# A change to a kernel

A Trainium2 kernel in Tile for eight cores. Each change is traced through the code before it is run; then its result is given, and at the end why.

## The inputs

From the reference program:

~~~python
D_MODEL = 1024
BATCH = 1
SEQ = 1024
DEPTH = 2
N_META = 16
CHUNK = 64
META_PAD = CHUNK - N_META
D_MIX = D_MODEL
LRU_WIDTH = D_MIX // 2
LRU_HEADS = 8
LRU_HEAD_DIM = LRU_WIDTH // LRU_HEADS
LRU_C = 8.0
CONV_WIDTH = 4
CONV_LEFT = 2
CONV_RIGHT = CONV_WIDTH - 1 - CONV_LEFT
GLA_WIDTH = D_MIX - LRU_WIDTH
GLA_HEADS = 4
GLA_DV = GLA_WIDTH // GLA_HEADS
GLA_DK = GLA_DV // 2
GLA_RANK = 16
GLA_GATE_NORM = 16.0
D_FF = 4 * D_MODEL
EPS = 1e-6
IN_WIDTHS = [LRU_WIDTH, LRU_WIDTH,
             GLA_HEADS * GLA_DK, GLA_HEADS * GLA_DK,
             GLA_WIDTH, GLA_WIDTH,
             GLA_RANK, GLA_RANK]
D_IN = int(sum(IN_WIDTHS))
IN_SPLITS = [int(s) for s in np.cumsum(IN_WIDTHS)[:-1]]
kernel_name = "bidir_hymba_rglru_gla_block"
_drawn_inputs = setup_float32
def setup_float32(seed: int = 0) -> dict:
    key = jax.random.key(0)
    ks = iter(jax.random.split(key, 40))
    nrm = lambda shape, scale: jax.random.normal(next(ks), shape, jnp.float32) * scale
    gain = lambda shape: 1.0 + nrm(shape, 0.05)
    def lam(shape):
        u = jax.random.uniform(next(ks), shape, jnp.float32, 0.9, 0.999)
        s = u ** (1.0 / LRU_C)
        return jnp.log(s) - jnp.log1p(-s)
    L = DEPTH
    return {
        "x": nrm((BATCH, SEQ, D_MODEL), 1.0),
        "meta_tokens": nrm((N_META, D_MODEL), 1.0),
        "norm_mix_pre": gain((L, D_MODEL)),
        "norm_mix_post": gain((L, D_MODEL)),
        "norm_mlp_pre": gain((L, D_MODEL)),
        "norm_mlp_post": gain((L, D_MODEL)),
        "w_in": nrm((L, D_MODEL, D_IN), D_MODEL ** -0.5),
        "conv_w": nrm((L, CONV_WIDTH, LRU_WIDTH), CONV_WIDTH ** -0.5),
        "conv_b": nrm((L, LRU_WIDTH), 0.01),
        "lru_wa_f": nrm((L, LRU_HEADS, LRU_HEAD_DIM, LRU_HEAD_DIM), LRU_HEAD_DIM ** -0.5),
        "lru_ba_f": nrm((L, LRU_WIDTH), 0.01),
        "lru_wx_f": nrm((L, LRU_HEADS, LRU_HEAD_DIM, LRU_HEAD_DIM), LRU_HEAD_DIM ** -0.5),
        "lru_bx_f": nrm((L, LRU_WIDTH), 0.01),
        "lru_lambda_f": lam((L, LRU_WIDTH)),
        "lru_wa_b": nrm((L, LRU_HEADS, LRU_HEAD_DIM, LRU_HEAD_DIM), LRU_HEAD_DIM ** -0.5),
        "lru_ba_b": nrm((L, LRU_WIDTH), 0.01),
        "lru_wx_b": nrm((L, LRU_HEADS, LRU_HEAD_DIM, LRU_HEAD_DIM), LRU_HEAD_DIM ** -0.5),
        "lru_bx_b": nrm((L, LRU_WIDTH), 0.01),
        "lru_lambda_b": lam((L, LRU_WIDTH)),
        "gla_wg_f": nrm((L, GLA_RANK, GLA_HEADS * GLA_DK), GLA_RANK ** -0.5),
        "gla_bg_f": nrm((L, GLA_HEADS * GLA_DK), 0.1),
        "gla_wg_b": nrm((L, GLA_RANK, GLA_HEADS * GLA_DK), GLA_RANK ** -0.5),
        "gla_bg_b": nrm((L, GLA_HEADS * GLA_DK), 0.1),
        "gla_head_norm": gain((L, GLA_WIDTH)),
        "w_out": nrm((L, D_MIX, D_MODEL), D_MIX ** -0.5),
        "w_mlp_up": nrm((L, D_MODEL, D_FF), D_MODEL ** -0.5),
        "w_mlp_down": nrm((L, D_FF, D_MODEL), D_FF ** -0.5),
    }
def setup_float32(seed=0):
    import zlib
    import numpy as np
    out = dict(_drawn_inputs(seed))
    spreads = {}
    factors = {'lru_ba_f': 51.006,
     'lru_bx_f': 34.426,
     'lru_ba_b': 47.313,
     'lru_bx_b': 31.446,
     'gla_bg_f': 3.101,
     'gla_bg_b': 3.131}
    for name, (base, spread) in spreads.items():
        noise = np.random.default_rng([zlib.crc32(name.encode()), seed]).standard_normal(out[name].shape)
        drawn = base * np.exp(spread * noise) if base else spread * noise
        out[name] = __import__('jax').numpy.asarray(drawn.astype(out[name].dtype))
    for name, factor in factors.items():
        out[name] = (out[name] * factor).astype(out[name].dtype)
    return out
def setup_inputs():
    return {k: jnp.asarray(v).astype(jnp.bfloat16) for k, v in setup_float32(0).items()}
~~~

## The kernel

This version passes the check below.

~~~python
import ml_dtypes
import numpy as np
import concourse.bass as bass
from concourse import mybir
from concourse.masks import make_identity
BF = mybir.dt.bfloat16
F32 = mybir.dt.float32
U8 = mybir.dt.uint8
ACT = mybir.ActivationFunctionType
ALU = mybir.AluOpType
GROUPS = [list(range(8))]
L = 2
D = 1024
T = 130
C = 65
NSLOT = 12
OUTST = 6
GATE0 = (4, 4)
GATE1 = (1, 2)
GATE2 = (16, 99)
EPS = 1e-6
COL_MASKA = 0
COL_SP = 1
COL_SN = 2
COL_HALO = 3
COL_ONEHOT = COL_HALO + 24
COL_MK = COL_ONEHOT + 64
COL_ADD = COL_MK + 64
COL_RST = COL_ADD + 8
PTW = COL_RST + 64
def input_shard_spec():
    return {}
def _pid_table():
    tab = np.zeros((8, 128, PTW), np.float32)
    for i in range(8):
        t = tab[i]
        t[:, COL_MASKA] = 0.0 if i == 0 else 1.0
        t[:64, COL_SP] = 1.0 / 16
        t[64:, COL_SP] = -1.0 / 16
        t[:, COL_SN] = -t[:, COL_SP]
        halo = np.zeros((8, 3), np.float32)
        if i > 0:
            halo[i - 1, 1:] = 1.0
        if i < 7:
            halo[i + 1, 0] = 1.0
        t[:, COL_HALO : COL_HALO + 24] = halo.reshape(-1)
        oh = np.zeros((8, 8), np.float32)
        if i > 0:
            oh[0:4, i - 1] = 1.0
        if i < 7:
            oh[4:8, 7 - (i + 1)] = 1.0
        t[:, COL_ONEHOT : COL_ONEHOT + 64] = oh.reshape(-1)
        for half in range(2):
            mk = np.zeros((8, 8), np.float32)
            add = np.zeros(8, np.float32)
            for j in range(8):
                for m in range(8):
                    if half == 0 and j < m < i:
                        mk[j, m] = 1.0
                    if half == 1 and i < m < j:
                        mk[j, m] = 1.0
                ok = j < i if half == 0 else j > i
                add[j] = 0.0 if ok else -30000.0
            t[half * 64 : half * 64 + 64, COL_MK : COL_MK + 64] = mk.reshape(-1)
            t[half * 64 : half * 64 + 64, COL_ADD : COL_ADD + 8] = add
        rst = np.ones((8, 8), np.float32)
        rst[:, 0] = 0.0
        t[:, COL_RST : COL_RST + 64] = rst.reshape(-1)
    return tab
def _sel_table():
    s = np.zeros((8, C + 16, C), ml_dtypes.bfloat16)
    for i in range(8):
        for r in range(16, C):
            s[i, r, r] = 1
        for r in range(16):
            s[i, r if i else C + r, r] = 1
    return s
def _tri_masks():
    s = np.arange(C)[:, None]
    t = np.arange(C)[None, :]
    m = np.zeros((C, 2, 128), np.uint8)
    m[:, 0, :C] = s <= t
    m[:, 1, :C] = s > t
    return m
def r_norm(q, l):
    return 16 * q + 8 * l
def r_convw(l):
    return 64 + 16 * l
def r_convb(l):
    return 96 + 4 * l
def r_lru(q, l):
    return 8 * q + 4 * l
def r_bg(l):
    return 56 + 4 * l
NR0, NR1 = 104, 64
ENG = mybir.EngineType
def kernel(tc, ins, outs):
    from contextlib import ExitStack
    with ExitStack() as es:
        es.enter_context(tc.manual_schedule(engines={ENG.PE, ENG.Activation, ENG.DVE, ENG.Pool}))
        _body(es, tc, ins, outs)
def _body(es, tc, ins, outs):
    nc = tc.nc
    V, A, G, PE = nc.vector, nc.scalar, nc.gpsimd, nc.tensor
    ptab_d = nc.inline_tensor(_pid_table(), name="ptab")
    sel_d = nc.inline_tensor(_sel_table(), name="seltab")
    tri_d = nc.inline_tensor(_tri_masks(), name="tri")
    pid = nc.sync.partition_id()
    stt = V.scalar_tensor_tensor
    cst = es.enter_context(tc.sbuf_pool(name="cst", bufs=1))
    wp = es.enter_context(tc.sbuf_pool(name="wp", bufs=NSLOT))
    act = es.enter_context(tc.sbuf_pool(name="act", bufs=1))
    pp = es.enter_context(tc.tile_pool(name="pp", bufs=3, space=bass.MemoryType.PSUM))
    pq = es.enter_context(tc.tile_pool(name="pq", bufs=2, space=bass.MemoryType.PSUM))
    def psum(dt=F32):
        if dt == F32:
            return pp.tile([128, 2, 512], F32, name="p", tag="p")
        return pp.tile([128, 2, 1024], BF, name="pb", tag="p")
    def ps1(dt=F32):
        return pq.tile([128, 512 if dt == F32 else 1024], dt, name="s" if dt == F32 else "sb", tag="s")
    def pblk(P):
        return P[:, :, 0:260].rearrange("p b (j t) -> p b j t", j=2)
    def sblk(X):
        return X.rearrange("p (b j) t -> p b j t", b=2)
    def pj(P, j):
        return P[:, j // 2, (j % 2) * T : (j % 2) * T + T]
    def mm(out, lhsT, rhs, start, stop):
        PE.matmul(out, lhsT, rhs, start=start, stop=stop, skip_group_check=True)
    def rsqrt(out, in_):
        A.activation(out, in_, ACT.Ln, bias=eps_t[:])
        A.activation(out, out, ACT.Exp, scale=-0.5)
    pt = cst.tile([128, PTW], F32, name="pt")
    sel = cst.tile([C + 16, C], BF, name="sel")
    x1t = act.tile([C, D], BF, name="x1t", tag="F1")
    x0t = act.tile([C + 16, D], BF, name="x0t", tag="F2")
    x = ins["x"]
    pid_a = nc.scalar.partition_id()
    R0 = cst.tile([64, 128], BF, name="R0")
    Rc = cst.tile([40, 128], BF, name="Rc")
    R1 = cst.tile([NR1, 128], BF, name="R1")
    Rn = cst.tile([16, 128], BF, name="Rn")
    names = ["norm_mix_pre", "norm_mix_post", "norm_mlp_pre", "norm_mlp_post"]
    A.dma_start(out=Rn[:], in_=ins[names[0]].rearrange("l (k p) -> (l k) p", p=128))
    A.dma_start(out=x0t[C : C + 16, :], in_=ins["meta_tokens"][:, :])
    nc.sync.dma_start(out=x1t[:], in_=x[0, bass.ds(pid * 130 + 49, C), :])
    A.dma_start(out=x0t[0:16, :], in_=x[0, bass.ds(((pid_a * 130 + 1008) % 1024).with_bounds(min_val=0, max_val=1008), 16), :])
    nc.sync.dma_start(out=x0t[16:C, :], in_=x[0, bass.ds(pid * 130, 49), :])
    A.dma_start(out=sel[:], in_=sel_d[bass.ds(pid_a, 1), :, :].rearrange("a p w -> (a p) w"))
    wzg = cst.tile([128, L, 8, 32], BF, name="wzg")
    wgb = cst.tile([32, L, 4, 128], BF, name="wgb")
    bd = cst.tile([128, 4, 4, 128], BF, name="bd")
    tri = cst.tile([C, 2, 128], U8, name="tri_s")
    def w3(nm, l):
        return ins[nm][l].rearrange("(k p) f -> p k f", p=128)
    ident = cst.tile([128, 128], BF, name="ident")
    make_identity(nc, ident[:])
    ones_d = cst.tile([128, 128], BF, name="ones_d")
    V.memset(ones_d[:], 1.0 / D)
    ones_v = cst.tile([128, 128], BF, name="ones_v")
    V.memset(ones_v[:], 1.0 / 128)
    one_t = cst.tile([128, 1], F32, name="one_t")
    V.memset(one_t[:], 1.0)
    tiny_t = cst.tile([128, 1], F32, name="tiny_t")
    V.memset(tiny_t[:], 1e-18)
    eps_t = cst.tile([128, 1], F32, name="eps_t")
    V.memset(eps_t[:], EPS)
    A.preload_act_table_set("natural_log_exp_and_others")
    lnq = cst.tile([128, 1], F32, name="lnq")
    V.memset(lnq[:], float(np.log(0.125)))
    seg = cst.tile([128, 4, 131], F32, name="seg")
    V.memset(seg[:], 1.0)
    V.memset(seg[:, :, 0:1], 0.0)
    V.memset(wgb[:], 0.0)
    gt = act.tile([128, 4, 131], F32, name="gt")
    V.memset(gt[:], 0.0)
    sF = act.tile([C, 2, 4, C], BF, name="sF")
    sB = act.tile([C, 2, 4, C], BF, name="sB")
    V.memset(sF[:], 0.0)
    V.memset(sB[:], 0.0)
    qz = act.tile([128, 4, T], BF, name="qz")
    V.memset(qz[:], 0.0)
    dz = act.tile([128, 8, T], F32, name="dz")
    V.memset(dz[:], 0.0)
    W = {}
    loads = []
    queue = []
    gate = [None]
    SYNC = mybir.DependencyInfo(mybir.DependencyClass.Sync, mybir.DependencyReason.DATA)
    def wload(out, in_):
        d = nc.sync.dma_start(out=out, in_=in_)
        if len(loads) >= OUTST:
            tc.add_manual_dep(d.ins, loads[-OUTST].ins.name, SYNC, reason="pace")
        if gate[0] is not None:
            tc.add_manual_dep(d.ins, gate[0].ins.name, SYNC, reason="after an exchange")
        loads.append(d)
    def load_cols(key, src, c0):
        t = wp.tile([128, 8, 512], BF, name="w", tag="w")
        for i in range(2):
            wload(t[:, 4 * i : 4 * i + 4, :], src[:, 4 * i : 4 * i + 4, c0 : c0 + 512])
        W[key] = t
    def small_loads():
        G.dma_start(out=R1[56:64, 0:64], in_=ins["gla_bg_f"].rearrange("l (h c) -> (l h) c", c=64))
        G.dma_start(out=R1[56:64, 64:128], in_=ins["gla_bg_b"].rearrange("l (h c) -> (l h) c", c=64))
        for l in range(L):
            G.dma_start(out=wgb[0:16, l, :, 0:64], in_=ins["gla_wg_f"][l].rearrange("r (h c) -> r h c", c=64))
            G.dma_start(out=wgb[16:32, l, :, 64:128], in_=ins["gla_wg_b"][l].rearrange("r (h c) -> r h c", c=64))
        G.dma_start(out=Rc[0:32, :], in_=ins["conv_w"].rearrange("l j (k p) -> (l j k) p", p=128))
        G.dma_start(out=Rc[32:40, :], in_=ins["conv_b"].rearrange("l (k p) -> (l k) p", p=128))
        for q, nm in enumerate(["lru_ba_f", "lru_bx_f", "lru_ba_b", "lru_bx_b", "lru_lambda_f", "lru_lambda_b", "gla_head_norm"]):
            G.dma_start(out=R1[8 * q : 8 * q + 8, :], in_=ins[nm].rearrange("l (k p) -> (l k) p", p=128))
    def late_loads():
        for q, nm in enumerate(names):
            G.dma_start(out=R0[16 * q : 16 * q + 16, :], in_=ins[nm].rearrange("l (k p) -> (l k) p", p=128))
        G.dma_start(out=tri[:], in_=tri_d[:, :, :])
    def bd_loads(l):
        for q, nm in enumerate(["lru_wa_f", "lru_wx_f", "lru_wa_b", "lru_wx_b"]):
            src = ins[nm][l].rearrange("(k e) i j -> e i k j", e=2)
            nc.sync.dma_start(out=bd[0:64, q, :, 0:64], in_=src[0])
            nc.sync.dma_start(out=bd[64:128, q, :, 64:128], in_=src[1])
    def q_cols(key, src, c0):
        def go():
            load_cols(key, src, c0)
        queue.append(go)
    def q_down(l, c):
        def go():
            t = wp.tile([128, 4, 1024], BF, name="w", tag="w")
            sd = ins["w_mlp_down"][l][512 * c : 512 * c + 512, :].rearrange("(k p) f -> p k f", p=128)
            for i in range(2):
                wload(t[:, 2 * i : 2 * i + 2, :], sd[:, 2 * i : 2 * i + 2, :])
            W[(l, "d", c)] = t
        queue.append(go)
    for l in range(L):
        wi, wo, wu = w3("w_in", l), w3("w_out", l), w3("w_mlp_up", l)
        for nm, c0 in (("x", 0), ("qk", 1024), ("v", 1536), ("gb", 512), ("go", 2048)):
            q_cols((l, nm), wi, c0)
        for i in range(2):
            q_cols((l, f"o{i}"), wo, 512 * i)
        for c in range(8):
            q_cols((l, "u", c), wu, 512 * c)
        for c in range(8):
            q_down(l, c)
    def issue(n, after=None):
        gate[0] = after
        for _ in range(min(n, len(queue))):
            queue.pop(0)()
        gate[0] = None
    def claim_qk(l):
        for key in "kq":
            W[l, key] = wp.tile([128, 8, 512], BF, name="w", tag="w")
            G.memset(W[l, key][:, 0, 0:1], 0.0)
    def dup_half(l, key, e, eng):
        tv = W[l, key][:].rearrange("p k (h e c) -> p k h e c", e=2, c=64)
        base = 256 * "qk".index(key)
        sv = W[l, "qk"][:, :, base : base + 256].rearrange("p k (h c) -> p k h c", c=64)
        if eng is A:
            A.activation(tv[:, :, :, e, :], sv, ACT.Copy)
        else:
            eng.tensor_copy(out=tv[:, :, :, e, :], in_=sv)
    def dup_qk(l, key):
        tv = W[l, key][:].rearrange("p k (h e c) -> p k h e c", e=2, c=64)
        base = 256 * "qk".index(key)
        sv = W[l, "qk"][:, :, base : base + 256].rearrange("p k (h c) -> p k h c", c=64)
        for e in range(2):
            V.tensor_copy(out=tv[:, :, :, e, :], in_=sv)
    small_loads()
    V.memset(bd[:], 0.0)
    issue(1)
    nc.sync.dma_start(out=wzg[:, 0], in_=w3("w_in", 0)[:, :, 2560:2592])
    issue(1)
    nc.sync.dma_start(out=pt[:], in_=ptab_d[bass.ds(pid, 1), :, :].rearrange("a p w -> (a p) w"))
    nc.sync.dma_start(out=wzg[:, 1], in_=w3("w_in", 1)[:, :, 2560:2592])
    bd_loads(0)
    h = act.tile([128, 8, T], F32, name="h")
    vec = cst.tile([128, NR0 + NR1], F32, name="vec")
    def vcol(q, l, k):
        c = r_norm(q, l) + k
        return vec[:, c : c + 1]
    vn = cst.tile([128, 16], F32, name="vn")
    pn = ps1(BF)
    PE.transpose(pn[:, 0:16], Rn[:, :], ident[0:16, 0:16])
    V.tensor_copy(vn[:], pn[:, 0:16])
    hg = act.tile([128, 8, T], BF, name="hg")
    sqn = act.tile([128, 8, T], BF, name="sqn")
    hn = act.tile([128, 8, T], BF, name="hn")
    rs = act.tile([128, T], F32, name="rs")
    Ph = ps1()
    for half in range(2):
        px = psum()
        for c in (1, 0):
            for j in range(4):
                ks = slice((half * 4 + j) * 128, (half * 4 + j + 1) * 128)
                o = pj(px, j)[:, c * C : c * C + C]
                if c:
                    mm(o, x1t[:, ks], ident[0:C, 0:C], j % 2 == 0, True)
                else:
                    mm(o, x0t[:, ks], sel[:], False, True)
        hs = slice(half * 4, half * 4 + 4)
        A.activation(sblk(h[:, hs, :]), pblk(px), ACT.Copy)
        for k in range(half * 4, half * 4 + 4):
            V.tensor_scalar(hg[:, k, :], h[:, k, :], vn[:, k : k + 1], None, ALU.mult)
    for half in range(2):
        hs = slice(half * 4, half * 4 + 4)
        A.activation(sqn[:, hs, :], h[:, hs, :], ACT.Square)
    dg1 = cst.tile([128, 16, 128], BF, name="dg")
    dg = [dg1, dg1]
    c4 = cst.tile([128, 2, L, 4], F32, name="c4")
    c4n = cst.tile([128, 2, L, 4], F32, name="c4n")
    hnh = cst.tile([128, L, 4], F32, name="hnh")
    def build_dg(l):
        for q in range(16):
            c = r_convw(l) + q
            if q % 2 and l == 0:
                A.activation(dg[l][:, q, :], ident[:], ACT.Copy, scale=vec[:, c : c + 1])
            else:
                V.tensor_scalar(dg[l][:, q, :], ident[:], vec[:, c : c + 1], None, ALU.mult)
    def param_vec():
        pv = ps1(BF)
        PE.transpose(pv[:, 0:40], Rc[:, :], ident[0:40, 0:40])
        V.tensor_copy(vec[:, 64:NR0], pv[:, 0:40])
        pv1 = ps1(BF)
        PE.transpose(pv1[:, 0:NR1], R1[:, :], ident[0:NR1, 0:NR1])
        V.tensor_copy(vec[:, NR0 : NR0 + NR1], pv1[:, 0:NR1])
    def norm_vec():
        pv = ps1(BF)
        PE.transpose(pv[:, 0:64], R0[:, :], ident[0:64, 0:64])
        A.activation(vec[:, 0:64], pv[:, 0:64], ACT.Copy)
    def param_prep():
        lam = vec[:, NR0 + 32 : NR0 + 48]
        f = "p d l k -> p (d l k)"
        sp = c4[:].rearrange(f)
        sn = c4n[:].rearrange(f)
        A.activation(sp, lam, ACT.Abs)
        A.activation(sp, sp, ACT.Exp, scale=-1.0)
        A.activation(sp, sp, ACT.Ln, bias=one_t[:])
        V.tensor_scalar(sn, lam, -1.0, 0.0, ALU.mult, ALU.max)
        V.tensor_tensor(sp, sp, sn, ALU.add)
        V.tensor_scalar(sp, sp, 4.0, None, ALU.mult)
        V.tensor_scalar(sn, sp, -1.0, None, ALU.mult)
        V.tensor_scalar(hnh[:].rearrange("p l k -> p (l k)"), vec[:, NR0 + 48 : NR0 + 56], 0.5, None, ALU.mult)
    def gather(cc, i, dst, src):
        cc.remote_dma_broadcast_einops(dst, src, remote_sem=cc.sems[i], repeat="R p f -> S p R f")
        cc.wait_inc(cc.sems[i], 16, acquire=[dst])
    def allgather(dst, src):
        with tc.collective(replica_groups=GROUPS, shared_outs=[dst], sems=1) as cc:
            cc.remote_dma_broadcast_einops(dst, src, remote_sem=cc.sems[0], repeat="R p f -> S p R f")
            cc.wait_inc(cc.sems[0], 16, acquire=[dst])
    def bias_mm(P, R, n, r0):
        for b in range(2):
            sel = ident[0:n, r0 + 2 * b : r0 + 2 * b + 2].unsqueeze(2).to_broadcast([n, 2, T])
            mm(P[:, b, 0:260], R[:, :], sel, True, False)
    def proj(P, w, rhs, korder=((0, 1, 2, 3), (4, 5, 6, 7))):
        st = [True, True]
        for ks in korder:
            for j in range(4):
                for k in ks:
                    mm(pj(P, j), w[:, k, j * 128 : j * 128 + 128], rhs[:, k, :], st[j // 2], k == korder[-1][-1])
                    st[j // 2] = False
    def bc(ap, n):
        return ap.unsqueeze(1).to_broadcast([128, n, T])
    def bc2(ap):
        return ap.unsqueeze(1).unsqueeze(1).to_broadcast([128, 2, 2, T])
    def residual(P0, P1, q, l, extra, nq, nl, stats):
        mg = act.tile([128, 8, T], BF, name="mg", tag="S1")
        Pr = ps1()
        for i, P in enumerate((P0, P1)):
            hs = slice(4 * i, 4 * i + 4)
            A.activation(sblk(sqn[:, hs, :]), pblk(P), ACT.Square)
            for j in range(4):
                k = 4 * i + j
                mm(Pr[:, 0:T], ones_d[:], sqn[:, k, :], k == 0, k == 7)
                if i == 0:
                    V.tensor_scalar(mg[:, k, :], pj(P, j), vcol(q, l, k), None, ALU.mult)
                else:
                    A.activation(mg[:, k, :], pj(P, j), ACT.Copy, scale=vcol(q, l, k))
        rp = act.tile([128, T], F32, name="rp")
        if extra is None:
            rsqrt(rp[:], Pr[:, 0:T])
        else:
            V.tensor_tensor(rp[:], Pr[:, 0:T], extra, ALU.add)
            A.activation(rp[:], rp[:], ACT.Ln)
            A.activation(rp[:], rp[:], ACT.Exp, scale=-0.5)
        tmp = act.tile([128, 8, T], F32, name="tmp", tag="F1")
        if nq is None:
            hb = act.tile([128, 8, T], BF, name="hb", tag="hn")
            for i in range(2):
                hs = slice(4 * i, 4 * i + 4)
                V.tensor_tensor(tmp[:, hs, :], mg[:, hs, :], bc(rp[:], 4), ALU.mult)
                V.tensor_tensor(hb[:, hs, :], h[:, hs, :], tmp[:, hs, :], ALU.add)
            return hb
        Ph = ps1()
        for i in range(2):
            hs = slice(4 * i, 4 * i + 4)
            V.tensor_tensor(tmp[:, hs, :], mg[:, hs, :], bc(rp[:], 4), ALU.mult)
            V.tensor_tensor(h[:, hs, :], h[:, hs, :], tmp[:, hs, :], ALU.add)
            for k in range(4 * i, 4 * i + 4):
                if i == 0:
                    A.activation(hg[:, k, :], h[:, k, :], ACT.Copy, scale=vcol(nq, nl, k))
                else:
                    V.tensor_scalar(hg[:, k, :], h[:, k, :], vcol(nq, nl, k), None, ALU.mult)
        for i in range(2):
            hs = slice(4 * i, 4 * i + 4)
            A.activation(sqn[:, hs, :], h[:, hs, :], ACT.Square)
        if nq == 0:
            dup_qk(nl, "k")
            dup_qk(nl, "q")
        return Ph
    def stats_mm(Ph):
        for k in range(8):
            mm(Ph[:, 0:T], ones_d[:], sqn[:, k, :], k == 0, k == 7)
    def mixer(l, Ph):
        eg = act.tile([128, 8, 12], BF, name="eg")
        tg = act.tile([128, 8, 4], F32, name="tg")
        gg = act.tile([128, 8, 512], BF, name="gg", tag="gg")
        lg = act.tile([128, 8, 16], F32, name="lg")
        with tc.collective(replica_groups=GROUPS, shared_outs=[eg[:], tg[:], gg[:], lg[:]], sems=4) as cc:
            return mixer_body(l, Ph, cc, eg, tg, gg, lg)
    def mixer_body(l, Ph, cc, eg, tg, gg, lg):
        Pz = ps1()
        Px = psum()
        for k in range(4):
            for j in range(4):
                mm(pj(Px, j), W[l, "x"][:, k, j * 128 : j * 128 + 128], hg[:, k, :], k == 0 and j % 2 == 0, False)
        stats_mm(Ph)
        rsqrt(rs[:], Ph[:, 0:T])
        for k in range(8):
            mm(Pz[0:32, 0:T], wzg[:, l, k, :], hg[:, k, :], k == 0, k == 7)
        for j in range(4):
            for k in range(4, 8):
                mm(pj(Px, j), W[l, "x"][:, k, j * 128 : j * 128 + 128], hg[:, k, :], False, k == 7)
        zg = act.tile([32, T], BF, name="zg")
        xb = act.tile([128, 4, T + 3], BF, name="xb")
        edge = act.tile([128, 12], BF, name="edge")
        e3 = edge[:].rearrange("p (j e) -> p j e", e=3)
        V.tensor_tensor(zg[:], Pz[0:32, 0:T], rs[0:32, :], ALU.mult)
        V.tensor_tensor(sblk(xb[:, :, 2 : 2 + T]), pblk(Px), bc2(rs[:]), ALU.mult)
        V.tensor_copy(e3[:, :, 0:1], xb[:, :, 2:3])
        V.tensor_copy(e3[:, :, 1:3], xb[:, :, T : T + 2])
        if l == 0:
            claim_qk(0)
        gather(cc, 0, eg[:], edge[:])
        if l == 0:
            late_loads()
            issue(1)
            dup_half(0, "k", 0, A)
        V.tensor_tensor(hn[:, 0:4], hg[:, 0:4], bc(rs[:], 4), ALU.mult)
        V.tensor_tensor(hn[:, 4:8], hg[:, 4:8], bc(rs[:], 4), ALU.mult)
        if l == 0:
            dup_half(0, "k", 1, V)
            param_vec()
        Pg = psum()
        bias_mm(Pg, R1, NR1, r_bg(l))
        for hd in range(4):
            mm(pj(Pg, hd), wgb[:, l, hd, :], zg[:], False, True)
        t1 = act.tile([128, 4, T], F32, name="t1", tag="F2")
        A.activation(sblk(t1[:]), pblk(Pg), ACT.Abs)
        A.activation(t1[:], t1[:], ACT.Exp, scale=-1.0)
        A.activation(t1[:], t1[:], ACT.Ln, bias=one_t[:])
        stt(sblk(gt[0:64, :, 0:T]), pblk(Pg)[0:64], 0.0, sblk(t1[0:64]), ALU.min, ALU.subtract)
        stt(sblk(gt[64:128, :, 1 : T + 1]), pblk(Pg)[64:128], 0.0, sblk(t1[64:128]), ALU.min, ALU.subtract)
        cum = act.tile([128, 4, 131], F32, name="cum")
        ff = "p h t -> p (h t)"
        V.tensor_tensor_scan(cum[:].rearrange(ff), seg[:].rearrange(ff), gt[:].rearrange(ff), 0.0, ALU.mult, ALU.add)
        tot = act.tile([128, 4], F32, name="tot")
        V.tensor_copy(tot[:].unsqueeze(2), cum[:, :, 130:131])
        if l == 0:
            build_dg(0)
            param_prep()
        A.preload_act_table_set("exp_and_others")
        ep = act.tile([128, 12, 8], F32, name="ep")
        g0 = G.tensor_tensor(out=ep[:].rearrange("p (j e) r -> p r j e", e=3), in0=eg[:].rearrange("p r (j e) -> p r j e", e=3), in1=pt[:, COL_HALO : COL_HALO + 24].rearrange("p (r e) -> p r e", e=3).unsqueeze(2).to_broadcast([128, 8, 4, 3]), op=ALU.mult)
        G.tensor_tensor(out=ep[:, :, 0:4], in0=ep[:, :, 0:4], in1=ep[:, :, 4:8], op=ALU.add)
        G.tensor_tensor(out=ep[:, :, 0:2], in0=ep[:, :, 0:2], in1=ep[:, :, 2:4], op=ALU.add)
        ep3 = ep[:].rearrange("p (j e) r -> p j e r", e=3)
        G.tensor_tensor(out=xb[:, :, 0:2], in0=ep3[:, :, 1:3, 0], in1=ep3[:, :, 1:3, 1], op=ALU.add)
        G.tensor_tensor(out=xb[:, :, T + 2 : T + 3], in0=ep3[:, :, 0:1, 0], in1=ep3[:, :, 0:1, 1], op=ALU.add)
        issue(GATE0[l], g0)
        Pk = psum()
        proj(Pk, W[l, "k"], hn)
        gather(cc, 1, tg[:], tot[:])
        mid = act.tile([128, 4, 2], F32, name="mid")
        V.tensor_copy(mid[:, :, 0:1], cum[:, :, 32:33])
        V.tensor_copy(mid[:, :, 1:2], cum[:, :, 97:98])
        dm = act.tile([128, 4, 2, C], F32, name="dm", tag="F2")
        V.tensor_tensor(dm[:], cum[:, :, 0:T].rearrange("p h (c t) -> p h c t", c=2), mid[:].unsqueeze(3).to_broadcast([128, 4, 2, C]), ALU.subtract)
        dmf = dm[:].rearrange("p h c t -> p h (c t)")
        e1 = act.tile([128, 4, T], F32, name="e1")
        e2 = act.tile([128, 4, T], F32, name="e2", tag="S3")
        if l == 0:
            dup_half(0, "q", 0, G)
        xe = act.tile([128, 5, 4], F32, name="xe")
        midT = mid[:].rearrange("p h c -> p c h")
        tot2 = tot[:].unsqueeze(1).to_broadcast([128, 2, 4])
        V.tensor_copy(xe[0:64, 0:2], midT[0:64])
        V.tensor_tensor(xe[64:128, 0:2], tot2[64:128], midT[64:128], ALU.subtract)
        V.tensor_tensor(xe[0:64, 2:4], tot2[0:64], midT[0:64], ALU.subtract)
        V.tensor_copy(xe[64:128, 2:4], midT[64:128])
        V.tensor_tensor(xe[:, 4], mid[:, :, 1], mid[:, :, 0], ALU.subtract)
        Pc = psum()
        bias_mm(Pc, Rc, 40, r_convb(l) - 64)
        for j in range(4):
            for q in range(4):
                mm(pj(Pc, j), dg[l][:, q * 4 + j, :], xb[:, j, q : q + T], False, q == 3)
        xc = act.tile([128, 4, T], BF, name="xc")
        A.activation(sblk(xc[:]), pblk(Pc), ACT.Copy)
        A.activation(e2[:], dmf, ACT.Exp, scale=pt[:, COL_SN : COL_SN + 1])
        A.activation(xe[:], xe[:], ACT.Exp, scale=1.0 / 16)
        Pv = psum()
        vt = act.tile([C, 2, 512], BF, name="vt")
        tr = act.tile([128, 2, 4, T], F32, name="tr", tag="F1")
        ti = act.tile([128, 2, 4, T], BF, name="ti", tag="S2")
        th = act.tile([128, 2, 4, T], F32, name="th")
        a8 = act.tile([128, 2, 4, T], F32, name="a8")
        a2 = act.tile([128, 2, 4, T], F32, name="a2", tag="F2")
        prod = act.tile([128, 2, 4, T], BF, name="prod", tag="S1")
        def values(c):
            for k in range(8):
                mm(Pv[0:C, c, :], hn[:, k, c * C : (c + 1) * C], W[l, "v"][:, k, :], k == 0, k == 7)
        def gates(dr):
            for q, dst in ((0, tr), (1, ti)):
                P = psum()
                bias_mm(P, R1, NR1, r_lru(2 * dr + q, l))
                for j in range(4):
                    mm(pj(P, j), bd[:, 2 * dr + q, j, :], xc[:, j, :], False, True)
                A.activation(sblk(dst[:, dr]), pblk(P), ACT.Tanh, scale=0.5)
        def decay(dr):
            stt(a8[:, dr], tr[:, dr], 1.0, c4[:, dr, l].unsqueeze(2).to_broadcast([128, 4, T]), ALU.add, ALU.mult)
            A.activation(th[:, dr], a8[:, dr], ACT.Tanh)
            A.activation(a2[:, dr], a8[:, dr], ACT.Exp, scale=-2.0)
            G.tensor_tensor(out=prod[:, dr], in0=ti[:, dr], in1=xc[:], op=ALU.mult)
            G.tensor_tensor(out=prod[:, dr], in0=prod[:, dr], in1=xc[:], op=ALU.add)
        values(0)
        gates(0)
        A.activation(e1[:], dmf, ACT.Exp, scale=pt[:, COL_SP : COL_SP + 1], bias=lnq[:])
        values(1)
        ke = act.tile([128, 4, T], BF, name="ke")
        qe = act.tile([128, 4, T], BF, name="qe")
        kh = act.tile([128, 4, 3, C], BF, name="kh")
        ke4 = ke[:].rearrange("p h (c t) -> p h c t", c=2)
        x2 = xe[:, 2:4].rearrange("p c h -> p h c").unsqueeze(3).to_broadcast([128, 4, 2, C])
        stt(sblk(ke[:]), sblk(e2[:]), 1e30, pblk(Pk), ALU.min, ALU.mult)
        V.tensor_tensor(kh[:, :, 0:2, :], ke4, x2, ALU.mult)
        for p0, c in ((0, 0), (64, 1)):
            V.tensor_tensor(kh[p0 : p0 + 64, :, 2, :], ke4[p0 : p0 + 64, :, c, :], xe[p0 : p0 + 64, 4].unsqueeze(2).to_broadcast([64, 4, C]), ALU.mult)
        decay(0)
        if l == 0:
            dup_half(0, "q", 1, V)
        A.activation(vt[:], Pv[0:C], ACT.Copy)
        gates(1)
        decay(1)
        kt = act.tile([C, 4, 3, 128], BF, name="kt")
        Pt0, Pt1 = ps1(BF), ps1(BF)
        for hd in range(4):
            for c in range(2):
                PE.transpose(Pt0[0:C, (hd * 2 + c) * 128 : (hd * 2 + c + 1) * 128], kh[:, hd, c, :], ident[:])
        for hd in range(4):
            PE.transpose(Pt1[0:C, hd * 128 : (hd + 1) * 128], kh[:, hd, 2, :], ident[:])
        stt(th[:, 0], a2[:, 0], 1.0, th[:, 0], ALU.add, ALU.mult)
        V.tensor_copy(kt[:, :, 0:2, :], Pt0[0:C, :].rearrange("p (h c n) -> p h c n", h=4, c=2))
        V.tensor_copy(kt[:, :, 2, :], Pt1[0:C, 0:512].rearrange("p (h n) -> p h n", h=4))
        stt(th[:, 1], a2[:, 1], 1.0, th[:, 1], ALU.add, ALU.mult)
        Pq = psum()
        proj(Pq, W[l, "q"], hn)
        stt(sblk(qe[:]), sblk(e1[:]), 1e30, pblk(Pq), ALU.min, ALU.mult)
        em = act.tile([128, 4, 8, 8], F32, name="em")
        mk = pt[:, COL_MK : COL_MK + 64].rearrange("p (j r) -> p j r", j=8)
        tgv = tg[:].rearrange("p r h -> p h r")
        for hd in range(4):
            V.tensor_tensor(em[:, hd], mk, tgv[:, hd].unsqueeze(1).to_broadcast([128, 8, 8]), ALU.mult)
        wj = act.tile([128, 4, 8], F32, name="wj")
        V.tensor_reduce(wj[:], em[:], mybir.AxisListType.X, ALU.add)
        V.tensor_tensor(wj[:], wj[:], pt[:, COL_ADD : COL_ADD + 8].unsqueeze(1).to_broadcast([128, 4, 8]), ALU.add)
        Pu = ps1()
        for hd in range(4):
            for c in range(2):
                mm(Pu[:, hd * 128 : (hd + 1) * 128], kt[:, hd, c, :], vt[:, c, hd * 128 : (hd + 1) * 128], hd == 0 and c == 0, c == 1)
        msg = act.tile([128, 512], BF, name="msg", tag="S4")
        A.preload_act_table_set("natural_log_exp_and_others")
        A.activation(a8[:, 0], a8[:, 0], ACT.Exp, scale=-1.0)
        A.activation(msg[:], Pu[:, :], ACT.Copy)
        gather(cc, 2, gg[:], msg[:])
        for dr in range(2):
            A.activation(th[:, dr], th[:, dr], ACT.Ln, bias=tiny_t[:])
            A.activation(th[:, dr], th[:, dr], ACT.Exp, scale=0.5)
        A.activation(a8[:, 1], a8[:, 1], ACT.Exp, scale=-1.0)
        A.activation(wj[:], wj[:], ACT.Exp, scale=1.0 / 16)
        qs = act.tile([128, 4, 2, C], BF, name="qs")
        g1 = G.tensor_tensor(out=qs[:], in0=qe[:].rearrange("p h (c t) -> p h c t", c=2), in1=xe[:, 0:2].rearrange("p c h -> p h c").unsqueeze(3).to_broadcast([128, 4, 2, C]), op=ALU.mult)
        issue(GATE1[l], g1)
        for p0, c in ((0, 1), (64, 0)):
            G.tensor_copy(out=qz[p0 : p0 + 64, :, c * C : c * C + C], in_=qe[p0 : p0 + 64, :, c * C : c * C + C])
        pr = act.tile([128, 2, 4, T], F32, name="pr")
        hl = act.tile([128, 2, 4, T], F32, name="hl")
        lm = act.tile([128, 8, 2], F32, name="lm")
        for d in range(2):
            s = th[:, d]
            e = slice(0, 1) if d == 0 else slice(T - 1, T)
            z = slice(T - 1, T) if d == 0 else slice(0, 1)
            def fl(ap):
                f = ap.rearrange("p j t -> p (j t)")
                return f if d == 0 else f[:, ::-1]
            def products():
                V.tensor_copy(dz[:, 4 * d : 4 * d + 4, e], a8[:, d, :, e])
                V.memset(a8[:, d, :, e], 0.0)
                V.tensor_tensor_scan(fl(pr[:, d]), fl(a8[:, d]), fl(dz[:, 4 * d : 4 * d + 4]), 0.0, ALU.mult, ALU.add)
                V.tensor_copy(lm[:, 4 * d : 4 * d + 4, 0:1], pr[:, d, :, z])
            if d == 0:
                products()
            stt(s, s, 0.5, prod[:, d], ALU.mult, ALU.mult)
            if d == 1:
                products()
            V.tensor_tensor_scan(fl(hl[:, d]), fl(a8[:, d]), fl(s), 0.0, ALU.mult, ALU.add)
            V.tensor_copy(lm[:, 4 * d : 4 * d + 4, 1:2], hl[:, d, :, z])
        wq = act.tile([128, 4, 8, T], BF, name="wq", tag="big")
        def scale_q(eng, hd, j):
            o, i, w = wq[:, hd, j, :], qs[:, hd].rearrange("p c t -> p (c t)"), wj[:, hd, j : j + 1]
            if eng is A:
                A.activation(o, i, ACT.Copy, scale=w)
            else:
                eng.tensor_scalar(o, i, w, None, ALU.mult)
        for j in range(8):
            scale_q(G, 3, j)
        gather(cc, 3, lg[:], lm[:].rearrange("p s e -> p (s e)"))
        hsum = a2[:, 0]
        g2 = G.tensor_tensor(out=hsum, in0=hl[:, 0], in1=hl[:, 1], op=ALU.add)
        issue(GATE2[l], g2)
        Pgb, Pgo = psum(), psum()
        proj(Pgb, W[l, "gb"], hn)
        proj(Pgo, W[l, "go"], hn)
        glru = act.tile([128, 4, T], BF, name="glru")
        A.activation(sblk(glru[:]), pblk(Pgb), ACT.Gelu_apprx_tanh)
        ggla = act.tile([128, 4, T], BF, name="ggla")
        A.activation(sblk(ggla[:]), pblk(Pgo), ACT.Tanh, scale=0.5)
        A.preload_act_table_set("natural_log_exp_and_others")
        PX = ps1()
        for hd in range(4):
            vs = slice(hd * 128, (hd + 1) * 128)
            mm(PX[0:64, vs], kt[:, hd, 2, 0:64], vt[:, 0, vs], True, True)
            mm(PX[64:128, vs], kt[:, hd, 2, 64:128], vt[:, 1, vs], True, True)
        X = act.tile([128, 4, 128], BF, name="X")
        A.activation(X[:].rearrange("p h v -> p (h v)"), PX[:, :], ACT.Copy)
        for hd in range(3):
            for j in range(4 if hd else 5):
                scale_q(A, hd, j)
        stt(sblk(ggla[:]), sblk(ggla[:]), 1.0, pblk(Pgo), ALU.add, ALU.mult)
        G.tensor_tensor(out=ggla[:], in0=ggla[:], in1=hnh[:, l].unsqueeze(2).to_broadcast([128, 4, T]), op=ALU.mult)
        for base, dst, mi in ((0, sF, 0), (64, sB, 1)):
            Ps = psum()
            for c in range(2):
                for hd in range(4):
                    PE.matmul(Ps[0:C, c, hd * C : (hd + 1) * C], ke[base : base + 64, hd, c * C : (c + 1) * C], qe[base : base + 64, hd, c * C : (c + 1) * C], start=True, stop=True)
            for c in range(2):
                V.copy_predicated(dst[:, c], tri[:, mi, 0:C].unsqueeze(1).to_broadcast([C, 4, C]), Ps[0:C, c, 0 : 4 * C].rearrange("p (h t) -> p h t", h=4))
        for hd in range(4):
            for j in range((5, 4, 4, 8)[hd], 8):
                scale_q(V, hd, j)
        Po = psum()
        st = [True, True]
        for hd in range(4):
            o = pj(Po, hd)
            for c in range(2):
                oc = o[:, c * C : (c + 1) * C]
                vv = vt[:, c, hd * 128 : (hd + 1) * 128]
                mm(oc, vv, sF[:, c, hd, :], st[hd // 2], False)
                st[hd // 2] = False
                mm(oc, vv, sB[:, c, hd, :], False, False)
            mm(o, X[:, hd, :], qz[:, hd, :], False, False)
        for hd in range(4):
            for j in range(8):
                mm(pj(Po, hd), gg[:, j, hd * 128 : (hd + 1) * 128], wq[:, hd, j, :], False, j == 7)
        osq = act.tile([128, 4, T], BF, name="osq", tag="S4")
        A.activation(sblk(osq[:]), pblk(Po), ACT.Square)
        Pm = psum()
        for b in range(2):
            PE.matmul(Pm[:, b, 0:260], ones_v[:], osq[:, 2 * b : 2 * b + 2, :], start=True, stop=True)
        y = act.tile([128, 8, T], BF, name="y", tag="S2")
        la = act.tile([128, 8, 8], F32, name="la")
        lh = act.tile([128, 8, 8], F32, name="lh")
        rst = pt[:, COL_RST : COL_RST + 64].rearrange("p (s r) -> p s r", s=8)
        lgv = lg[:].rearrange("p r (s e) -> p e s r", e=2)
        hin = act.tile([128, 8], F32, name="hin")
        V.tensor_tensor(la[:, 0:4], lgv[:, 0, 0:4, :], rst[:, 0:4], ALU.mult)
        V.tensor_tensor(la[:, 4:8], lgv[:, 0, 4:8, ::-1], rst[:, 4:8], ALU.mult)
        V.tensor_copy(lh[:, 0:4], lgv[:, 1, 0:4, :])
        V.tensor_copy(lh[:, 4:8], lgv[:, 1, 4:8, ::-1])
        f64 = "p s r -> p (s r)"
        V.tensor_tensor_scan(lh[:].rearrange(f64), la[:].rearrange(f64), lh[:].rearrange(f64), 0.0, ALU.mult, ALU.add)
        V.tensor_tensor(lh[:], lh[:], pt[:, COL_ONEHOT : COL_ONEHOT + 64].rearrange("p (s r) -> p s r", s=8), ALU.mult)
        V.tensor_reduce(hin[:], lh[:], mybir.AxisListType.X, ALU.add)
        for d in range(2):
            for j in range(4):
                stt(hsum[:, j], pr[:, d, j], hin[:, 4 * d + j : 4 * d + j + 1], hsum[:, j], ALU.mult, ALU.add)
        V.tensor_tensor(y[:, 0:4, :], hsum, glru[:], ALU.mult)
        V.tensor_tensor(sblk(ggla[:]), pblk(Po), sblk(ggla[:]), ALU.mult)
        rso = act.tile([128, 4, T], F32, name="rso", tag="S3")
        A.activation(sblk(rso[:]), pblk(Pm), ACT.Ln, bias=eps_t[:])
        A.activation(rso[:], rso[:], ACT.Exp, scale=-0.5)
        V.tensor_tensor(y[:, 4:8, :], ggla[:], rso[:], ALU.mult)
        if l == 0:
            norm_vec()
        P0, P1 = psum(), psum()
        for ks in ((0, 1, 2, 3), (4, 5, 6, 7)):
            for i, P in enumerate((P0, P1)):
                for j in range(4):
                    for k in ks:
                        mm(pj(P, j), W[l, f"o{i}"][:, k, j * 128 : j * 128 + 128], y[:, k, :], k == 0 and j % 2 == 0, k == 7)
        return residual(P0, P1, 1, l, None, 2, l, True)
    def mlp(l, Ph):
        hid = act.tile([128, 32, T], BF, name="hid", tag="big")
        ms2 = act.tile([128, T], F32, name="ms2")
        for c in range(8):
            P = psum()
            proj(P, W[l, "u", c], hg)
            rl = act.tile([128, 4, T], BF, name="rl", bufs=2)
            A.activation(sblk(rl[:]), pblk(P), ACT.Relu)
            V.tensor_tensor(hid[:, 4 * c : 4 * c + 4, :], rl[:], rl[:], ALU.mult)
            if c == 1:
                stats_mm(Ph)
                V.tensor_scalar(ms2[:], Ph[:, 0:T], EPS, None, ALU.add)
                V.tensor_tensor(ms2[:], ms2[:], ms2[:], ALU.mult)
                V.tensor_scalar(ms2[:], ms2[:], EPS, None, ALU.mult)
            if c == 2 and l == 0:
                build_dg(1)
                bd_loads(1)
        Pd = [psum(), psum()]
        for c in range(8):
            if c == 4 and l == 0:
                claim_qk(1)
                issue(4)
            for i in range(2):
                for j in range(4):
                    for k in range(4):
                        mm(pj(Pd[i], j), W[l, "d", c][:, k, (4 * i + j) * 128 : (4 * i + j + 1) * 128], hid[:, 4 * c + k, :], c == 0 and k == 0 and j % 2 == 0, c == 7 and k == 3)
        if l == 0:
            return residual(Pd[0], Pd[1], 3, l, ms2[:], 0, 1, True)
        return residual(Pd[0], Pd[1], 3, l, ms2[:], None, None, False)
    Ph = mixer(0, Ph)
    Ph = mlp(0, Ph)
    Ph = mixer(1, Ph)
    hb = mlp(1, Ph)
    ob = act.tile([C, 2, D], BF, name="ob", tag="F2")
    out = outs[0][0]
    og = [wp.tile([C, 8, 512], BF, name="og", tag="w") for _ in range(4)]
    with tc.collective(replica_groups=GROUPS, shared_outs=[t[:] for t in og], sems=4) as cc:
        for c in range(2):
            P = psum(BF)
            for k in range(8):
                PE.transpose(P[0:C, 0, k * 128 : (k + 1) * 128], hb[:, k, c * C : (c + 1) * C], ident[:])
            for f in range(2):
                cs = slice(f * 512, f * 512 + 512)
                if f == 0:
                    V.tensor_copy(ob[:, c, cs], P[0:C, 0, cs])
                else:
                    A.activation(ob[:, c, cs], P[0:C, 0, cs], ACT.Copy)
                t = og[2 * c + f]
                gather(cc, 2 * c + f, t[:], ob[:, c, cs])
    for c in range(2):
        for f in range(2):
            cs = slice(f * 512, f * 512 + 512)
            t = og[2 * c + f]
            dst = out[114:1024, cs].rearrange("(r c p) d -> p c r d", p=C, c=2)[:, c]
            nc.sync.dma_start(out=dst, in_=t[:, 1:8, :])
            if c == 0:
                nc.sync.dma_start(out=out[0:49, cs], in_=t[16:C, 0, :])
            else:
                nc.sync.dma_start(out=out[49:114, cs], in_=t[:, 0, :])
~~~

## The check

Each version is built for the chip and then run in the instruction-level simulator with its race detector on. The run must end, and the outputs must be finite and agree with the reference within bounds. A version can fail by a data race, a semaphore race, a deadlock, NaN or inf, wrong values, a read of memory that it has not written, or a refusal by the build. The simulator fills memory that was never written with NaN and refuses most reads of bytes that still belong to an earlier tile. Tile gives a tile its slot at its first write; tiles of one tag take their slots in the order in which the code first writes them, while other ready work may be reordered; a deadlock over slots is found when the kernel is built.

## Change 1, to the kernel above

~~~diff
--- before.py
+++ after.py
@@ -2,6 +2,7 @@
 import numpy as np
 import concourse.bass as bass
 from concourse import mybir
+from concourse.libnrt import PhysicalAddress, get_dma_mask_from_physical, logical_to_physical_core_id
 from concourse.masks import make_identity
 BF = mybir.dt.bfloat16
 F32 = mybir.dt.float32
@@ -737,26 +738,36 @@
     Ph = mlp(0, Ph)
     Ph = mixer(1, Ph)
     hb = mlp(1, Ph)
-    ob = act.tile([C, 2, D], BF, name="ob", tag="F2")
+    ob = act.tile([C, 2, 2, 512], BF, name="ob", tag="F2")
     out = outs[0][0]
     og = [wp.tile([C, 8, 512], BF, name="og", tag="w") for _ in range(4)]
     with tc.collective(replica_groups=GROUPS, shared_outs=[t[:] for t in og], sems=4) as cc:
+        for f in range(2):
+            for c in range(2):
+                P = psum(BF)
+                for k in range(4):
+                    PE.transpose(P[0:C, 0, k * 128 : (k + 1) * 128], hb[:, 4 * f + k, c * C : (c + 1) * C], ident[:])
+                if c == 0:
+                    V.tensor_copy(ob[:, f, c, :], P[0:C, 0, 0:512])
+                else:
+                    A.activation(ob[:, f, c, :], P[0:C, 0, 0:512], ACT.Copy)
+        for arm in tc.SwitchCoreId([ENG.Pool]):
+            rank = arm.logical % 8
+            def phys(r):
+                return logical_to_physical_core_id(arm.logical - rank + r, arm.node_id_4)
+            masks = [get_dma_mask_from_physical(phys(r), phys(0)) for r in range(8)]
+            to = PhysicalAddress.from_phys(phys(0))
+            for f in range(2):
+                for c in range(2):
+                    i = 2 * f + c
+                    cc.remote_dma(og[i][:, rank, :], ob[:, f, c, :], remote_sem=cc.sems[i], pid=to.pnc, routing_id=to.rid, dma_engine_mask=masks[rank])
+            if rank == 0:
+                for i in range(4):
+                    cc.wait_inc(cc.sems[i], sum(m.bit_count() for m in masks), acquire=[og[i][:]])
+    for f in range(2):
         for c in range(2):
-            P = psum(BF)
-            for k in range(8):
-                PE.transpose(P[0:C, 0, k * 128 : (k + 1) * 128], hb[:, k, c * C : (c + 1) * C], ident[:])
-            for f in range(2):
-                cs = slice(f * 512, f * 512 + 512)
-                if f == 0:
-                    V.tensor_copy(ob[:, c, cs], P[0:C, 0, cs])
-                else:
-                    A.activation(ob[:, c, cs], P[0:C, 0, cs], ACT.Copy)
-                t = og[2 * c + f]
-                gather(cc, 2 * c + f, t[:], ob[:, c, cs])
-    for c in range(2):
-        for f in range(2):
             cs = slice(f * 512, f * 512 + 512)
-            t = og[2 * c + f]
+            t = og[2 * f + c]
             dst = out[114:1024, cs].rearrange("(r c p) d -> p c r d", p=C, c=2)[:, c]
             nc.sync.dma_start(out=dst, in_=t[:, 1:8, :])
             if c == 0:
~~~

### Trace

**Step 1. Inventory, in the diff's order.**
- Import: `PhysicalAddress`, `get_dma_mask_from_physical` and `logical_to_physical_core_id`, used at build time.
- `ob` goes from `[C, 2, D]` to `[C, 2, 2, 512]` under tag "F2", with index order f, c.
- The transposes become four groups of four instead of two groups of eight. Each group takes one `psum(BF)` tile.
- The four `gather` calls go. In their place `tc.SwitchCoreId([ENG.Pool])` holds four `cc.remote_dma` calls per arm, and one arm holds four waits.
- The store loop runs f outside and c inside, and reads `og[2 * f + c]`.

**Step 2. `ob` space and indices.** The old row is 2·1024·2 = 4096 bytes and the new one is 2·2·512·2 = 4096 bytes. The tag holds `t1`, `dm`, `a2` and `x0t` as before, and `a2` is larger at 2·4·130·4 = 4160 bytes. Nothing grows.

**Step 3. Transposes.** Do the columns still match?
- First trip, f=0, c=0: k=0..3 reads `hb[:, 0..3, 0:65]` into columns 0..511 of bank 0, and `V.tensor_copy` takes `P[0:C, 0, 0:512]` to `ob[:, 0, 0, :]`.
- Middle trip, f=0, c=1: tokens 65..129 of the same blocks go through ScalarE to `ob[:, 0, 1, :]`.
- Last trip, f=1, c=1: `hb[:, 4..7, 65:130]` goes to `ob[:, 1, 1, :]`, which holds model columns 512..1023.

Each transpose output is [65, 128] bf16, unit step and even length, starting at byte 256·k. The Trainium skill's PSUM page says a 2-byte transpose places elements properly when each pair fills an aligned word, and that it always overwrites. The reads of PSUM are by VectorE and ScalarE, which that page allows.

**Step 4. PSUM slots.** Four tiles of tag "p" share three slots. The fourth tile needs a slot that one of the first three frees; the first one's only reader is the `V.tensor_copy` of trip one. That copy waits on nothing later, so no cycle arises. Each tile occupies its own banks, and one engine drains each tile after the PE has written it.

**Step 5. Remote destinations on core 0.** Arm `rank` sends `ob[:, f, c, :]`, [65, 512], to `og[i][:, rank, :]`, also [65, 512], with i = 2f+c. Rank 0 writes row 0, rank 3 row 3 and rank 7 row 7, so the rows are disjoint. `to = PhysicalAddress.from_phys(phys(0))` is the same target in every arm: all 32 transfers end on core 0.

Could a transfer land while core 0 still uses a weight in that slot? The collective keeps `shared_outs=[t[:] for t in og]`, and the language gives a collective ready signals that peers wait for. The expansion of that signal is not printed, but the declaration that asks for it is unchanged.

**Step 6. Semaphore arithmetic on core 0.** `cc.sems[i]` takes one transfer from each of eight ranks. The wait asks for `sum(m.bit_count() for m in masks)`, the number of engines named over all eight masks. The DMA page says that participating engines each post an increment after their data. The earlier `gather` waited for 16 over eight sources, or two per source; masks of two engines each would give 8·2 = 16 again, and the new count follows the masks in any case. Since the threshold is the full sum, no partial set of arrivals meets it, and each i has its own semaphore. How `remote_dma` counts a mask is not printed. On core 0 the stores come behind `acquire=[og[i][:]]`.

**Step 7. Store indices.** Position f=1, c=0 reads `og[2]`, which was filled with i = 2·1+0 = 2, holding columns 512..1023 of chunk 0. `dst` takes chunk c of each rank's rows within 114..1023, 910 = 7·130 over both chunks, paired with `t[:, 1:8, :]`. `out[0:49]` takes rows 16..64 of rank 0, and `out[49:114]` takes its 65 rows of chunk 1. Core 0 would store the correct result.

**Step 8. The same stores on core 3.** Who writes `og` in core 3's SBUF? The removed line was `gather(cc, 2 * c + f, t[:], ob[:, c, cs])`, and `gather` broadcasts to every core and waits on each. In the new code core 3's arm has rank = 3. Its four transfers carry `pid=to.pnc, routing_id=to.rid` for core 0, and every other arm has that target too. No transfer has core 3 as its destination, and no local instruction writes `og`.

The wait is under `if rank == 0:`, so core 3 neither waits nor acquires. The store loop stands outside the switch and has no rank guard: `nc.sync.dma_start(out=dst, in_=t[:, 1:8, :])` runs on all eight cores.

**Step 9. What those bytes hold.** `og` is cut from `wp` under tag "w", the twelve slots of weight tiles. An `og` row is 8·512·2 = 8192 bytes, the same as a weight tile. By then the slots have cycled through many weights, so on cores 1 to 7 the four slots still hold earlier `[128, 8, 512]` or `[128, 4, 1024]` weights. Declaring `shared_outs` gives the tile its slot in the program, but neither that nor naming `og[i]` as a remote destination on core 0 moves a byte into cores 1 to 7.

The check refuses most reads of bytes that belong to an earlier tile. If that tracking is by executed writes on each core, the first refused read is the store of `og[0][:, 1:8, :]`.

**Step 10. Does anything close it?** A result taken from core 0 alone would make the stray values on the other cores harmless to the comparison, and the printed lines do not say whose output is compared. That would not remove the read itself. If the read were tolerated and all outputs compared, the weights would appear as finite wrong values. The waits stay in core 0's arm, where all increments arrive, so no core waits for a missing signal.

**Step 11. Weighing.** Layout, slots, counts and the path through core 0 hold. The fault is the unguarded store on cores 1 to 7, which reads `og` that nothing wrote there. It occurs on every schedule, ahead of any comparison of values. The forecast is a refused read of an earlier tile's bytes. The remaining doubt is whether the checker counts the symbolic remote write as filling the tile and compares core 0 only.

Verdict before the run: it reads memory that it has not written, or goes out of bounds (chance of passing: 36 in 100).

### Result

The version read memory that it had not written, or went out of bounds.

~~~text
concourse.bass_interp.WorkerFailure: Worker process crashed during simulation: 5 (exit code 1), 6 (exit code 1), 8 (exit code 1)
Worker 5 raised RuntimeError: Attempt to read data for sbuf tensor og_2987 (id: 216) accessed memory that's potentially conflicting with
- w_2043 (line 198, id: 177)
(The other workers' errors are in this exception's `raised`, and on stderr.)
~~~

## Trying a fix

Steps 8 and 9 found this. Worker 5's refused read is of `og_2987` (id 216), whose bytes still belong to `w_2043` (id 177, line 198). Both are tag "w" slots. The repair tried is to confine all twelve stores to the arm whose core receives.

~~~diff
--- before.py
+++ after.py
@@ -765,12 +765,12 @@
                 for i in range(4):
                     cc.wait_inc(cc.sems[i], sum(m.bit_count() for m in masks), acquire=[og[i][:]])
-    for f in range(2):
-        for c in range(2):
-            cs = slice(f * 512, f * 512 + 512)
-            t = og[2 * f + c]
-            dst = out[114:1024, cs].rearrange("(r c p) d -> p c r d", p=C, c=2)[:, c]
-            nc.sync.dma_start(out=dst, in_=t[:, 1:8, :])
-            if c == 0:
-                nc.sync.dma_start(out=out[0:49, cs], in_=t[16:C, 0, :])
-            else:
-                nc.sync.dma_start(out=out[49:114, cs], in_=t[:, 0, :])
+                for f in range(2):
+                    for c in range(2):
+                        cs = slice(f * 512, f * 512 + 512)
+                        t = og[2 * f + c]
+                        dst = out[114:1024, cs].rearrange("(r c p) d -> p c r d", p=C, c=2)[:, c]
+                        G.dma_start(out=dst, in_=t[:, 1:8, :])
+                        if c == 0:
+                            G.dma_start(out=out[0:49, cs], in_=t[16:C, 0, :])
+                        else:
+                            G.dma_start(out=out[49:114, cs], in_=t[:, 0, :])
~~~

Only rank 0's arm now reads `og`, and each store there waits for that arm's announced count. The stores move to `G` because the switch covers only Pool; all four sends of the arm precede them, so no send waits behind a store. Two risks remain: cores 1 to 7 leave their outputs unwritten, which fails if those are compared, and the mask count or a local DMA inside an arm may hide a second fault. The path otherwise looks sound. Chance of passing: 66 in 100.

The patched version passed the check.

The pass confirms that the unguarded stores were the fault and that cores 1 to 7 need not write their `out`. The patch cures it: only the receiving core reads `og`, with sends to core 0 kept. It gives up issuing the stores from `nc.sync`; they now sit in Pool's queue. "all twelve stores" is false: four trips of two make eight. The patched version was not run on a chip.

## Why change 1 failed

The checker's rule decides: most reads of bytes that still belong to an earlier tile are refused, and these stores' reads are among them. Before the change, `gather` broadcast to every core and filled each row of `og`, so unguarded stores were safe everywhere. On a chip the stale read would put unused bytes into the `out` of cores 1 to 7, and core 0's data is untouched, so likely only the checker objects (not run).

The trace in hindsight. The forecast was right, by the real cause. Steps 8 and 9 decided it.

Step 8 is false in "core 3 neither waits nor acquires": stores after the join wait for the largest count over the arms, which the join pads on core 3, so the wait is met without data. Step 10 repeats this in "The waits stay in core 0's arm".

The other counts hold: 4096 and 4160 bytes, 8192 per row, 910 = 7·130. Step 6's two engines per mask was a guess, and step 5 rested on an unprinted ready signal.

The failing result settles step 11's first doubt: a remote write does not count as filling the other cores' tiles. The patched version settles step 10's question about whose output is compared: it passes although cores 1 to 7 store nothing.

To carry over. When a broadcast to all cores is replaced by sends to one core, check every later read of the destination that still runs on the other cores, and ask which write on that core, after the slot's earlier tile, fills it.
